# A change to a kernel

A Trainium2 kernel in Tile. Each change is traced through the code before it is run; then its result is given, and at the end why.

## The inputs

From the reference program:

~~~python
D_MODEL = 1024
BATCH = 1
SEQ = 128
DEPTH = 2
DEC_BATCH = 1
DEC_SEQ = 512
PAST_LEN = 128
GRID_W = 64
N_MIXERS = 2
N_ATTN_LAYERS = (DEPTH + 1) // 2
N_REC_LAYERS = DEPTH // 2
N_HEADS = 16
N_KV_HEADS = 4
HEAD_DIM = D_MODEL // N_HEADS
AXIS_DIM = HEAD_DIM // 2
ATTN_WIDTH = N_HEADS * HEAD_DIM
KV_WIDTH = N_KV_HEADS * HEAD_DIM
Q_BLOCK = 128
ROPE_THETA = 10000.0
REC_EXPAND = 128
N_REC_HEADS = D_MODEL // REC_EXPAND
REC_DK = REC_EXPAND
REC_DV = D_MODEL // N_REC_HEADS
REC_KEY_WIDTH = N_REC_HEADS * REC_DK
REC_VAL_WIDTH = N_REC_HEADS * REC_DV
CHUNK = 16
NORM_EPS = 1e-6
LN_EPS = 1e-5
DEEPNORM_ALPHA = (2.0 * DEPTH) ** 0.25
DEEPNORM_BETA = (8.0 * DEPTH) ** -0.25
kernel_name = "hybrid_gqa_hgrn2_diffusion_step"
_drawn_inputs = setup_inputs
def setup_inputs(seed: int = 0) -> dict:
    key = jax.random.key(seed)
    ks = jax.random.split(key, 20)
    f32 = jnp.float32
    attn_in_w = 2 * ATTN_WIDTH + 2 * KV_WIDTH
    rec_in_w = 3 * REC_KEY_WIDTH + 2 * REC_VAL_WIDTH
    return {
        'x_prompt': jax.random.normal(ks[0], (BATCH, SEQ, D_MODEL), f32),
        'x_sample': jax.random.normal(ks[1], (DEC_BATCH, DEC_SEQ, D_MODEL), f32),
        'cache_k': jax.random.normal(ks[2], (DEC_BATCH, N_ATTN_LAYERS, PAST_LEN, N_KV_HEADS, HEAD_DIM), f32),
        'cache_v': jax.random.normal(ks[3], (DEC_BATCH, N_ATTN_LAYERS, PAST_LEN, N_KV_HEADS, HEAD_DIM), f32),
        'state_rec': 0.5 * jax.random.normal(ks[4], (DEC_BATCH, N_REC_LAYERS, 2, N_REC_HEADS, REC_DK, REC_DV), f32),
        'c': jax.random.normal(ks[5], (DEC_BATCH, D_MODEL), f32),
        'c_ctx': jax.random.normal(ks[6], (D_MODEL,), f32),
        'ada_w': 0.3 * D_MODEL ** -0.5 * jax.random.normal(ks[7], (DEPTH, D_MODEL, 3 * D_MODEL), f32),
        'ada_b': 0.02 * jax.random.normal(ks[8], (DEPTH, 3 * D_MODEL), f32),
        'attn_w_in': D_MODEL ** -0.5 * jax.random.normal(ks[9], (N_ATTN_LAYERS, D_MODEL, attn_in_w), f32),
        'attn_q_gain': 1.0 + 0.05 * jax.random.normal(ks[10], (N_ATTN_LAYERS, HEAD_DIM), f32),
        'attn_k_gain': 1.0 + 0.05 * jax.random.normal(ks[11], (N_ATTN_LAYERS, HEAD_DIM), f32),
        'attn_w_out': DEEPNORM_BETA * ATTN_WIDTH ** -0.5 * jax.random.normal(ks[12], (N_ATTN_LAYERS, ATTN_WIDTH, D_MODEL), f32),
        'rec_w_in': D_MODEL ** -0.5 * jax.random.normal(ks[13], (N_REC_LAYERS, D_MODEL, rec_in_w), f32),
        'rec_lower_bounds': 0.1 * jax.random.normal(ks[14], (DEPTH, 2, REC_KEY_WIDTH), f32),
        'rec_norm_gain': 1.0 + 0.05 * jax.random.normal(ks[15], (N_REC_LAYERS, REC_DV), f32),
        'rec_w_out': DEEPNORM_BETA * REC_VAL_WIDTH ** -0.5 * jax.random.normal(ks[16], (N_REC_LAYERS, REC_VAL_WIDTH, D_MODEL), f32),
        'ln_gain': 1.0 + 0.05 * jax.random.normal(ks[17], (DEPTH, D_MODEL), f32),
        'ln_bias': 0.02 * jax.random.normal(ks[18], (DEPTH, D_MODEL), f32),
    }
def setup_inputs(seed=0):
    import zlib
    import numpy as np
    out = dict(_drawn_inputs(seed))
    spreads = {}
    factors = {'cache_k': 8.0,
     'cache_v': 8.0,
     'state_rec': 8.0,
     'attn_q_gain': 8.0,
     'attn_w_out': 5.79,
     'rec_norm_gain': 28.04}
    for name, (base, spread) in spreads.items():
        noise = np.random.default_rng([zlib.crc32(name.encode()), seed]).standard_normal(out[name].shape)
        drawn = base * np.exp(spread * noise) if base else spread * noise
        out[name] = jnp.asarray(drawn.astype(out[name].dtype))
    for name, factor in factors.items():
        out[name] = (out[name] * factor).astype(out[name].dtype)
    return out
~~~

## The kernel

This version passes the check below. Parts that the changes do not touch are left out, as marked.

~~~python
import math
from collections import deque
from contextlib import ExitStack
import numpy as np
import concourse.bass as bass
import concourse.tile as tile
from concourse import mybir
from concourse._compat import with_exitstack
F32 = mybir.dt.float32
F32R = mybir.dt.float32r
U8 = mybir.dt.uint8
AF = mybir.ActivationFunctionType
ALU = mybir.AluOpType
AX = mybir.AxisListType
P = 128
D = 1024
KT = D // P
TS = 4
TT = 5
NT = TT * P
CW = 256
NH = 16
NKV = 4
HD = 64
RH = 8
GRID_W = 64
ROPE_THETA = 10000.0
# ... lines 28 to 43 stand in the diff
def view(t, off, dims):
    base = t[:]
    return bass.AP(base.tensor, base.offset + off, [list(base.ap[0])] + [list(d) for d in dims])
class Side:
    def __init__(self, *items):
        self.items = list(items)
    def step(self):
        while self.items:
# ... lines 52 to 66 left out
def weave(main, side, ratio):
    acc = 0.0
    for _ in main:
        acc += ratio
        while acc >= 1.0:
            acc -= 1.0
            side.step()
def drain(gen):
    for _ in gen:
        pass
@with_exitstack
def hybrid_step(ctx: ExitStack, tc: tile.TileContext, a: dict, o: dict):
    nc = tc.nc
    PSUM = bass.MemoryType.PSUM
    def pool(name, bufs, **kw):
        return tc.tile_pool(name=name, bufs=bufs, **kw)
    const = ctx.enter_context(pool("const", 1))
    tiny = ctx.enter_context(pool("tiny", 4))
    rawp = ctx.enter_context(pool("rawp", 3))
    dram = ctx.enter_context(pool("dram", 1, space=bass.MemoryType.DRAM))
    pools = {}
    def bank2(name):
        return pools["b2"].tile([P, 2, 512], F32, tag="b2", name=name)
    def bank1(name):
        if "b1" not in pools:
            return bank2(name)[:, 0, :]
        return pools["b1"].tile([P, 512], F32, tag="b1", name=name)
    class Phase:
        def __init__(self, n2, n1):
            self.st = ExitStack()
            if n2:
                pools["b2"] = self.st.enter_context(pool("b2", n2, space=PSUM))
            pools.pop("b1", None)
            if n1:
                pools["b1"] = self.st.enter_context(pool("b1", n1, space=PSUM))
        def close(self):
            self.st.close()
# ... lines 104 to 108 left out
    ident = const.tile([P, P], F32, name="ident")
    nc.scalar.dma_start(ident, a["ident"])
    sel = const.tile([P, 2], F32, name="sel")
    nc.scalar.dma_start(sel, a["sel"])
    adab = const.tile([P, 2, 3, KT], F32, name="adab")
    nc.scalar.dma_start(adab, a["ada_b"])
    nc.vector.tensor_scalar(adab[:, :, 1, :], adab[:, :, 1, :], 1.0, None, ALU.add)
    identr = const.tile([P, P], F32R, name="identr")
# ... lines 117 to 135 stand in the diff
            raw = (raw0 if start else rawp).tile([P, 1024], F32, tag="raw", name="raw")
            nc.sync.dma_start(raw, piece(src))
            ahead.append((src, raw))
    def piece(src):
        name, c, i = src
        return a[name][c][:, i * 1024:(i + 1) * 1024]
    def split_piece(hi, lo, src, lo_eng=None):
        pump()
        got, raw = ahead.popleft()
        assert got == src, (got, src)
        nc.scalar.copy(hi, raw)
        (lo_eng or nc.gpsimd).tensor_tensor(lo, raw, hi.bitcast(F32), ALU.subtract)
        pump()
    LEAD_LO = [(nc.gpsimd, nc.vector)[i] for i in LEAD]
    rings = []
    turn = {"whi": 0, "wlo": 0}
    def wtile(shape, dt, tag, name):
        ring = rings[turn[tag] % len(rings)]
        turn[tag] += 1
        return ring.tile(shape, dt, tag=tag, name=name)
    class Weights:
        def __init__(self, name, c, engs=None):
            self.h, self.l = [], []
            for i in range(2):
                hi = wtile([P, 1024], F32R, tag="whi", name="whi")
                lo = wtile([P, 1024], F32R, tag="wlo", name="wlo")
                split_piece(hi, lo, (name, c, i), engs and engs[i])
                self.h.append(hi[:].rearrange("p (k n) -> p k n", k=4))
                self.l.append(lo[:].rearrange("p (k n) -> p k n", k=4))
        def hi(self, k):
            return self.h[k // 4][:, k % 4, :]
        def lo(self, k):
            return self.l[k // 4][:, k % 4, :]
    def take(src):
        pump()
        got, raw = ahead.popleft()
# ... lines 172 to 174 left out
    def ada_mms(ps, layer, c, i):
        raw = take((f"ada_w{layer}", c, i))
        for q in range(4):
            nc.tensor.matmul(ps[32 * q:32 * q + 32, :CW], sil[:, 4 * i + q, :], raw[:, q * CW:(q + 1) * CW],
                             start=(i == 0), stop=(i == 1))
        pump()
    def ada_row(ps):
        row = rowp.tile([P, CW], F32, tag="row", name="row")
        nc.vector.tensor_copy(row, ps[:, :CW])
        return row
    def ada_out(layer, c, row):
        part, c4 = divmod(c, 4)
        ps = bank1("adaps2")
        for j in range(2):
            nc.tensor.matmul(ps[:, 2 * j:2 * j + 2], row[:, j * P:(j + 1) * P], sel, start=True, stop=True)
        src = ps[:, :4].rearrange("p (a b) -> p a b", a=2)
# ... lines 191 to 196 left out
        def spread():
            ps2 = bank1("gateps")
# ... lines 199 to 204 left out
    def ada_gen(chunks):
# ... lines 206 to 224 left out
    def feat_mms(ps, w, mt, j, hhi, hlo):
        c, t = slice(mt * P, (mt + 1) * P), slice(*HALVES[j])
        for k in range(KT):
            nc.tensor.matmul(ps[:, :320], w.hi(k)[:, c], hhi[:, k, t], start=(k == 0), stop=False)
            nc.tensor.matmul(ps[:, :320], w.hi(k)[:, c], hlo[:, k, t], start=False, stop=False)
            nc.tensor.matmul(ps[:, :320], w.lo(k)[:, c], hhi[:, k, t], start=False, stop=(k == KT - 1))
    def tok_gen(out, w, tt, hhi, hlo):
        t = slice(tt * P, (tt + 1) * P)
        for k in range(KT):
            nc.tensor.matmul(out, hhi[:, k, t], w.hi(k), start=(k == 0), stop=False)
            nc.tensor.matmul(out, hhi[:, k, t], w.lo(k), start=False, stop=False)
            nc.tensor.matmul(out, hlo[:, k, t], w.hi(k), start=False, stop=(k == KT - 1))
            if k % 4 == 3:
                yield
    def halves(t):
        return t.rearrange("p (a b) -> p a b", a=2)
    xd = [a["xs"][tt * P:(tt + 1) * P, :] for tt in range(TS)] + [a["xp"]]
    x1d = [dram.tile([P, D], F32, name=f"x1d{tt}") for tt in range(TT)]
    yd = [o["ys"][tt * P:(tt + 1) * P, :] for tt in range(TS)] + [o["yp"]]
# ... lines 244 to 250 stand in the diff
    GATES1 = [(1, 8 + i) for i in range(4)]
# ... lines 252 to 259 stand in the diff
        order.extend(ada_pieces(ADA_B[c]))
    order.extend(ada_pieces(ADA_B[3]))
    order.extend(("attn_w_out", nh, i) for nh, i in PIECES)
    order.extend(("rec_w_in", h, SECTION[i]) for h in range(RH) for i in range(5))
    order.extend(ada_pieces(GATES1))
    order.extend(("rec_w_out", nh, i) for nh, i in PIECES)
    gate = [None, None]
    left = ctx.enter_context(ExitStack())
# ... lines 268 to 270 left out
    def rpool(name, bufs):
        return right.enter_context(pool(name, bufs, side="right"))
    hp = lpool("hp", 1)
    hhi = hp.tile([P, KT, NT], F32R, tag="hhi", name="hhi")
    hlo = hp.tile([P, KT, NT], F32R, tag="hlo", name="hlo")
    gsp = lpool("gsp", 1)
    xt = gsp.tile([P, TT, D], F32, tag="gs", name="xt")
    gate[0] = gsp.tile([P, 2, D], F32, tag="gate", name="gate0")
    qtab = rpool("qtab", 1)
    cosq = qtab.tile([P, TS, HD], F32, name="cosq")
    sinq = qtab.tile([P, TS, HD], F32, name="sinq")
    qg = qtab.tile([P, HD], F32, name="qg")
    r0 = ExitStack()
    raw0 = r0.enter_context(pool("raw0", RAW_START, side="right"))
    pq = ExitStack()
    prep = pq.enter_context(pool("prep", 1))
# ... lines 287 to 308 stand in the diff
            nc.gpsimd.dma_start(g, a[nm].to_broadcast((P, HD)))
# ... lines 310 to 343 stand in the diff
    KC = 768
    kk = kvp.tile([P, NKV, KC], F32R, name="kk")
    klo = kvp.tile([P, 2, KC], F32R, name="klo")
    VW = 3 * HD
    vv = kvp.tile([P, 6, NKV, VW], F32R, name="vv")
    UNITS = ((0, 2), (2, 2), (4, 1))
# ... lines 350 to 356 stand in the diff
        nc.scalar.activation(sq[:, :w], ps[:, :w], AF.Square)
        ss = tiny.tile([P, 8], F32, tag="ss", name="ss")
        nc.vector.tensor_reduce(ss[:, :4 * n], view(sq, 0, [[HD, 4 * n], [1, HD]]), AX.X, ALU.add)
        rstd = tiny.tile([P, 8], F32, tag="rstd", name="rstd")
        if root:
            nc.scalar.activation(rstd[:, :4 * n], ss[:, :4 * n], AF.Sqrt, bias=eps[:, 0:1], scale=1.0 / HD)
            nc.vector.reciprocal(rstd[:, :4 * n], rstd[:, :4 * n])
        else:
            rsqrt(rstd[:, :4 * n], ss[:, :4 * n], 1.0 / HD, NORM_EPS)
        return rstd
    def rms_apply(ps, n, rstd):
        w = n * CW
        qn = prep.tile([P, 2 * CW], F32, tag="qn", name="qn")
# ... lines 370 to 378 stand in the diff
            return r
        u = prep.tile([P, 2 * CW], F32, tag="u", name="u")
        nc.gpsimd.tensor_tensor(heads4(u[:, :w], n), heads4(qn[:, :w], n),
                                view(sin, tt0 * HD, [[HD, n], [0, 4], [1, HD]]), ALU.mult)
        nc.vector.tensor_tensor(heads4(r[:, :w], n), heads4(qn[:, :w], n),
                                view(cos, tt0 * HD, [[HD, n], [0, 4], [1, HD]]), ALU.mult)
        nc.vector.tensor_tensor(view(r, 0, [[32, 8 * n], [16, 2], [1, 16]]),
                                view(r, 0, [[32, 8 * n], [16, 2], [1, 16]]),
                                view(u, 16, [[32, 8 * n], [-16, 2], [1, 16]]), ALU.add)
        return r
    def split_k(r, n, col):
        s2 = prep.tile([P, 1024], F32R, tag="s2", name="s2", bufs=2)
        sl = rtab.tile([P, 2 * CW], F32R, tag="sl", name="sl", bufs=2)
        nc.scalar.copy(view(s2, 0, [[P, 4 * n], [HD, 2], [1, HD]]), view(r, 0, [[HD, 4 * n], [0, 2], [1, HD]]))
        nc.vector.tensor_tensor(view(sl, 0, [[HD, 4 * n], [1, HD]]), view(r, 0, [[HD, 4 * n], [1, HD]]),
                                view(s2, 0, [[P, 4 * n], [1, HD]]).bitcast(F32), ALU.subtract)
        def back():
            for i in range(n):
                ps, ps2 = bank_any("kps"), bank_any("kps2")
                pr, pr2 = ps.bitcast(F32R), ps2.bitcast(F32R)
                for kv in range(NKV):
                    s = i * 512 + kv * P
                    nc.tensor.transpose(pr[:, kv * P:(kv + 1) * P], s2[:, s:s + P], identr)
                for j in range(2):
                    s = i * CW + j * P
                    nc.tensor.transpose(pr2[:, j * P:(j + 1) * P], sl[:, s:s + P], identr)
                c = slice(col + i * P, col + (i + 1) * P)
                nc.scalar.copy(kk[:, :, c], ps.rearrange("p (a b) -> p a b", a=NKV))
                nc.vector.tensor_copy(klo[:, :, c], ps2[:, :2 * P].rearrange("p (a b) -> p a b", a=2))
        return back
    def split_v(src, slot, n):
        for i in range(n):
            c = src[:, i * CW:(i + 1) * CW].rearrange("p (h d) -> p h d", h=NKV)
            mid = vv[:, slot + i, :, HD:2 * HD]
            nc.scalar.copy(mid, c)
            for e in (0, 2):
                nc.vector.tensor_tensor(vv[:, slot + i, :, e * HD:(e + 1) * HD], c, mid.bitcast(F32), ALU.subtract)
    def q_split(r, tt0, n, odd, X, alloc):
        s2 = prep.tile([P, 1024], F32R, tag="s2", name="qs2", bufs=2)
        rv = view(r, 0, [[HD, 4 * n], [1, HD]])
        hv = view(s2, HD * odd, [[P, 4 * n], [1, HD]])
        nc.scalar.copy(hv, rv)
        nc.vector.tensor_tensor(view(s2, HD * (1 - odd), [[P, 4 * n], [1, HD]]), rv, hv.bitcast(F32), ALU.subtract)
        def back(i):
            pt = alloc("qps")
            pr = pt[:].bitcast(F32R)
            for h in range(4):
                s = i * 512 + h * P
                nc.tensor.transpose(pr[:, h * P:(h + 1) * P], s2[:, s:s + P], identr)
            c0 = (tt0 + i) * P
            nc.scalar.copy(X[:, :, c0:c0 + P], pt[:].rearrange("p (a b) -> p a b", a=4))
        return back
    def tok_unit(w, tt0, n, name):
        ps = bank1(name)
# ... lines 433 to 435 left out
    def q_gen(c, X):
# ... lines 437 to 440 left out
        for tt0, n in UNITS:
# ... lines 442 to 448 left out
            qn = rms_apply(ps, n, rstd)
            r = rope_apply(qn, tt0, n, cosq, sinq, qg)
            yield
            pend = (q_split(r, tt0, n, c % 2, X, bank1), n)
        yield
        for i in range(pend[1]):
            pend[0](i)
# ... lines 456 to 528 stand in the diff
        nc.tensor.matmul(out, X[base:base + HD, h, t0:t0 + P], klo[base:base + HD, c // 2, k0:k1], start=False, stop=True)
    def split_pt(ps, w):
        phi = sm.tile([P, 512], F32R, tag="ph", name="ph", bufs=2)
        plo = sm.tile([P, 512], F32R, tag="pl", name="pl", bufs=2)
        nc.scalar.copy(phi[:, :w], ps[:, :w])
        defer(D_LO, lambda: nc.vector.tensor_tensor(plo[:, :w], ps[:, :w], phi[:, :w].bitcast(F32), ALU.subtract))
        return phi, plo
    later = []
# ... lines 537 to 546 left out
        for _, fn in due:
# ... lines 548 to 552 left out
    def av_out(pot, gt):
        t = sm.tile([P, CW], F32, tag="av", name="av", bufs=2)
        dims = gt.shape[1:]
        for j in range(2):
            own, other = slice(HD * j, HD * (j + 1)), slice(HD * (1 - j), HD * (2 - j))
            pc = slice(j * CW, (j + 1) * CW)
            nc.scalar.copy(t[own, :], pot[other, pc])
# ... lines 560 to 567 stand in the diff
            X = Xs[c]
            psc = bank2("pscp")
            for h in range(4):
                score_mms(psc[:, 0, h * P:(h + 1) * P], X, c, h, TS * P, 640, 768)
            nm = tiny.tile([P, 4], F32, tag="nm", name="nmp")
            nc.vector.tensor_reduce(nm, psc[:, 0, :].rearrange("p (a b) -> p a b", a=4), AX.X, ALU.max, negate=True)
            p = st["p"] = prob_tile("pp")
            su = tiny.tile([P, 4], F32, tag="su", name="sup")
# ... lines 576 to 578 left out
            def scale():
                rs = tiny.tile([P, 4], F32, tag="rc", name="rcp")
                nc.vector.reciprocal(rs, su)
                nc.gpsimd.tensor_tensor(view(p, 0, [[P, 4], [1, P]]), view(p, 0, [[P, 4], [1, P]]),
                                        view(rs, 0, [[1, 4], [0, P]]), ALU.mult)
            defer(D_SCALE, scale)
        def trans():
            pt = bank1("ptp")
            for h in range(4):
                nc.tensor.transpose(pt[:, h * P:(h + 1) * P], st["p"][:, h * P:(h + 1) * P], ident)
# ... lines 589 to 595 stand in the diff
                av_mms(pot[:, j * CW + pr * P:j * CW + (pr + 1) * P], 5, c, j, phi[:, hs], plo[:, hs], True, True)
            av_out(pot, gs[:, 2 * c:2 * c + 2, 512:])
        return c, [front], [trans, None, None, apply]
    live = {}
    front_of = [0]
    back_of = [0]
    def sample_unit(c, h, qh):
        j = h % 2
        ps, pts = {}, {}
        def front(i):
# ... lines 606 to 613 left out
            def scale():
                rs = tiny.tile([P, 4], F32, tag="rc", name="rc")
                nc.vector.reciprocal(rs[:, 0:1], su[:, 0:1])
                nc.gpsimd.tensor_scalar(p, p, rs[:, 0:1], 1.0, ALU.mult, ALU.mult)
            defer(D_SCALE, scale)
        def trans(k0, m):
            pt = bank1("pt")
            for i in range(m):
                for q in range(2):
                    nc.tensor.transpose(pt[:, i * 256 + q * P:i * 256 + (q + 1) * P],
                                        ps[q][:, (k0 + i) * P:(k0 + i + 1) * P], ident)
# ... lines 625 to 631 stand in the diff
                s = slice(i * 256, (i + 1) * 256)
                av_mms(pot[:, j * CW:(j + 1) * CW], k0 + i, c, j, phi[:, s], plo[:, s], k0 + i == 0, k0 + i == 4)
            if j == 1 and k0 == 4:
                av_out(pot, gs[:, 2 * c + h // 2, qh * 256:(qh + 1) * 256])
        return c, [lambda: front(0), lambda: front(1)], [lambda: trans(0, 2), lambda: trans(2, 2), lambda: apply(0, 2),
                                                        lambda: trans(4, 1), lambda: apply(2, 2), None, lambda: apply(4, 1)]
    def att_gen(side):
# ... lines 639 to 643 left out
        def fronts(u):
            if u >= len(units):
                return []
            c, fr, _ = units[u]
# ... lines 648 to 657 left out
        for u in range(len(units)):
            back_of[0] = units[u][0]
            fr = fronts(u + AHEAD)
            for n, b in enumerate(units[u][2]):
# ... lines 662 to 664 left out
                if n in (1, 3) and fr:
                    run(fr.pop(0))
                    yield
            for f in fr:
                run(f)
# ... lines 670 to 675 stand in the diff
            hi = wpool.tile([P, 1024], F32R, tag=f"wohi{nh}{i}", name="wohi")
            lo = wpool.tile([P, 1024], F32R, tag=f"wolo{nh}{i}", name="wolo")
            wo[nh, i] = tuple(t[:].rearrange("p (k n) -> p k n", k=2) for t in (hi, lo))
            split_piece(hi, lo, ("attn_w_out" if layer == 0 else "rec_w_out", nh, i), (nc.gpsimd, nc.vector)[i % 2])
            yield
    def split_act(dst_hi, dst_lo, src, eng=None):
        nc.scalar.copy(dst_hi, src)
        (eng or nc.vector).tensor_tensor(dst_lo, src, dst_hi.bitcast(F32), ALU.subtract)
    def split_gs(ks):
        for k in ks:
            split_act(hhi[:, k, :], hlo[:, k, :], gs[:, k, :], nc.gpsimd)
            yield
    ws = ExitStack()
    woa, wr = [], []
    def prefetch_gen():
        wb.close()
        pq.close()
        wr.append(lpool("wr", 2))
        woa.append(ws.enter_context(pool("woa", 1)))
        yield from wo_gen(0, PIECES[:2], woa[0])
# ... lines 696 to 709 stand in the diff
    wr = wr[0]
    rings[:] = [wr]
    ph = Phase(4, 0)
    h1p = rpool("h1p", 1)
    h1lo = h1p.tile([P, KT, NT], F32R, tag="h1lo", name="h1lo")
    cs = ExitStack()
    lnp = cs.enter_context(pool("lnp", 1, side="right"))
    wob = cs.enter_context(pool("wob", 1, side="right"))
    def out_mms(ps, tt, nh, ghi, glo, ks=range(KT)):
        t = slice(tt * P, (tt + 1) * P)
        for k in ks:
            hi, lo = wo[nh, k // 2]
# ... lines 722 to 724 left out
    class Norm:
        def __init__(self, layer, tt, ps=None):
# ... lines 727 to 734 left out
            self.st = tiny.tile([P, 2, 6], F32, tag="st", name="st")
        def half(self, nh):
# ... lines 737 to 762 left out
    drain(split_gs(range(6, 8)))
    h1hi = gsp.tile([P, KT, NT], F32R, tag="gs", name="h1hi")
    drain(wo_gen(0, PIECES[2:], wob))
# ... lines 766 to 775 left out
        for ft in range(KT):
# ... lines 777 to 802 left out
            hi = wr.tile([P, 1024], F32R, tag="whi", name="rhi")
            lo = wr.tile([P, 1024], F32R, tag="wlo", name="rlo")
# ... lines 805 to 879 left out
    for tt, nh in ((0, 0), (1, 0), (0, 1), (1, 1), (2, 0), (2, 1), (3, 0), (3, 1), (4, 0), (4, 1)):
# ... lines 881 to 897 left out
    ghi = hp.tile([P, KT, NT], F32R, tag="hhi", name="ghi")
    glo = hp.tile([P, KT, NT], F32R, tag="hlo", name="glo")
# ... lines 900 to 906 left out
    mst = g1.tile([P, 7, P], F32, tag="kt", name="mst")
# ... lines 908 to 958 left out
        kt = g1.tile([P, D], F32, tag="kt", name="kt")
# ... lines 960 to 984 left out
        on = g1.tile([P, NT], F32, tag="on", name="on")
        ss = tiny.tile([P, 8], F32, tag="ss", name="sso")
# ... lines 987 to 1004 left out
        side = Side(("g", gla_gen(*last))) if last else Side()
# ... lines 1006 to 1009 left out
    outs = {}
    def tail_gen():
        yield from ada_gen(GATES1)
        w1 = gsp.tile([P, 5, 1024], F32R, tag="gs", name="w1")
        w2 = h1p.tile([P, 5, 1024], F32R, tag="h1lo", name="w2")
        w3 = g2.tile([P, 2, 1024], F32R, tag="A", name="w3")
        slots = [w1[:, i, :] for i in range(5)] + [w2[:, i, :] for i in range(5)] + [w3[:, i, :] for i in range(2)]
        for n, (nh, i) in enumerate(PIECES):
            if n < 6:
                hi, lo = slots[2 * n], slots[2 * n + 1]
            else:
                hi = wr.tile([P, 1024], F32R, tag="whi", name="whi")[:]
                lo = wr.tile([P, 1024], F32R, tag="wlo", name="wlo")[:]
# ... lines 1023 to 1025 left out
        for tt in range(2):
# ... lines 1027 to 1031 left out
    side = Side(("t", tail_gen()))
# ... lines 1033 to 1045 left out
    for tt in range(TT):
# ... lines 1047 to 1057 left out
def _constants():
    n = TS * P
    rows = np.repeat(np.arange(n // GRID_W, dtype=np.float32), GRID_W)
# ... lines 1061 to 1064 left out
    cos = np.cos(np.concatenate([ar, ar, ac, ac], axis=-1))
    sin = np.sin(np.concatenate([ar, -ar, ac, -ac], axis=-1))
# ... lines 1067 to 1078 left out
def _chunks(w, c=CW):
    k, n = w.shape
    return w.reshape(k // P, P, n // c, c).transpose(2, 1, 0, 3).reshape(n // c, P, -1)
def _layout(inputs):
    g = {k: np.asarray(v) for k, v in inputs.items()}
    r = _constants()
    r["xs"], r["xp"] = g["x_sample"][0], g["x_prompt"][0]
    r["cond"] = np.stack([g["c"][0], g["c_ctx"]]).reshape(2, KT, P).transpose(2, 1, 0)
    r["ada_w0"], r["ada_w1"] = _chunks(g["ada_w"][0]), _chunks(g["ada_w"][1])
    r["ada_b"] = g["ada_b"].reshape(2, 3, KT, P).transpose(3, 0, 1, 2)
# ... lines 1089 to 1094 stand in the diff
    r["lb"] = g["rec_lower_bounds"].reshape(2, 2, RH, P).transpose(3, 0, 1, 2)
    r["norm_gain"] = g["rec_norm_gain"].reshape(P, 1)
    r["ln_c0"] = np.stack([g["ln_gain"][0], g["ln_bias"][0]]).reshape(2, KT, P).transpose(2, 0, 1)
    r["ln_g"], r["ln_b"] = g["ln_gain"], g["ln_bias"]
    return {k: np.ascontiguousarray(v) for k, v in r.items()}
def kernel(**inputs):
# ... lines 1101 to 1116 left out
~~~

## The check

Each version is built for the chip and then run in the instruction-level simulator with its race detector on. The run must end, and the outputs must be finite and agree with the reference within bounds. A version can fail by a data race, a semaphore race, a deadlock, NaN or inf, wrong values, a read of memory that it has not written, or a refusal by the build. The simulator fills memory that was never written with NaN and refuses most reads of bytes that still belong to an earlier tile. Tile gives a tile its slot at its first write; tiles of one tag take their slots in the order in which the code first writes them, while other ready work may be reordered; a deadlock over slots is found when the kernel is built.

## Change 1, to the kernel above

~~~diff
--- before.py
+++ after.py
@@ -28,16 +28,16 @@
 NORM_EPS = 1e-6
 LN_EPS = 1e-5
 ADA_CUT = (3, 6, 9)
-X_AT = 1
 ALPHA = 4.0 ** 0.25
 HALVES = ((0, 320), (320, 640))
 RAW_AHEAD = 2
-KEEP = 1
 LEAD = (1, 1)
 RAW_START = 8
+EARLY = 2
 H_DVE = (6, 7)
 D_SCALE = 2
 D_LO = 1
+ROOT = False
 SIDE_T = 2.2
 SIDE_B = 0.5
 SIDE_L1 = 0.6
@@ -117,19 +117,19 @@
     nc.vector.tensor_copy(identr, ident)
     eps = const.tile([P, 1], F32, name="eps")
     nc.vector.memset(eps, NORM_EPS)
-    mhalf = const.tile([P, 8], F32, name="mhalf")
+    mhalf = const.tile([P, NKV * TT], F32, name="mhalf")
     nc.vector.memset(mhalf, -0.5)
     shsc = [const.tile([P, 2, KT, 2], F32, name=f"shsc{i}") for i in range(2)]
     def rsqrt(out, in_, scale, eps):
         n = in_.shape[-1]
-        t = tiny.tile([P, 8], F32, tag="rs", name="rs_t")
+        t = tiny.tile([P, NKV * TT], F32, tag="rs", name="rs_t")
         nc.vector.tensor_scalar(t[:, :n], in_, scale, eps, ALU.mult, ALU.add)
         nc.gpsimd.tensor_tensor(out, t[:, :n], mhalf[:, :n], ALU.pow)
     ahead = deque()
     order = deque()
     def pump():
         while order:
-            start = order[0][0] == "ada_w0" and order[0][1] < 8
+            start = order[0] in FIRST
             if len(ahead) >= (RAW_START if start else RAW_AHEAD):
                 break
             src = order.popleft()
@@ -244,7 +244,6 @@
     def pieces(name, c, n=2):
         return [(name, c, i) for i in range(n)]
     PIECES = [(nh, i) for nh in range(2) for i in range(4)]
-    START = [4 * part + c4 for c4 in range(4) for part in range(2)]
     ADA = [(0, 8 + i) for i in range(4)] + [(1, i) for i in range(8)]
     ADA_AT = (0,) + ADA_CUT + (len(ADA),)
     ADA_B = [ADA[ADA_AT[n]:ADA_AT[n + 1]] for n in range(4)]
@@ -252,8 +251,11 @@
     def ada_pieces(part):
         return [p for l, c in part for p in pieces(f"ada_w{l}", c)]
     SECTION = (3, 0, 1, 2, 4)
-    order.extend(ada_pieces([(0, c) for c in START]))
-    for c in (4, 5, 0, 6, 7, 8, 9):
+    for c4 in range(4):
+        order.extend(ada_pieces([(0, 4 * part + c4) for part in range(2)]))
+        order.append(("attn_kv", 0, c4))
+    FIRST = set(order)
+    for c in (0, 6, 7, 8, 9):
         order.extend(pieces("attn_w_in", c))
     for c in range(3):
         order.extend(pieces("attn_w_in", c + 1))
@@ -287,22 +289,25 @@
     wb = ExitStack()
     wpb = wb.enter_context(pool("wpb", 2))
     wa = ExitStack()
-    ph = Phase(2, 3)
-    pop = ph.st.enter_context(pool("pop", 1, space=PSUM))
+    ph = Phase(0, 3)
+    pst = ExitStack()
+    pacc = pst.enter_context(pool("pacc", 1, space=PSUM))
     spin = [0]
     def bank_any(name):
+        if not pop:
+            return bank1(name)[:]
+        n = spin[0] % 6
         spin[0] += 1
-        n = spin[0] % 6
-        if n in (0, 3):
+        if n < 2:
             return bank2(name)[:, 0, :]
-        return pop.tile([P, 512], F32, tag="po", name=name)[:] if n == 5 else bank1(name)[:]
+        return pop[0].tile([P, 512], F32, tag="po", name=name)[:] if n == 2 else bank1(name)[:]
     rtab = wa.enter_context(pool("rtab", 1))
-    wpa = wa.enter_context(pool("wpa", 3))
-    rings[:] = [wpb, wpa, wpa, wpb, wpa]
+    wpa = wa.enter_context(pool("wpa", 2))
+    rings[:] = [wpb, wpa]
     cosk = rtab.tile([P, TS, HD], F32, name="cosk")
     sink = rtab.tile([P, TS, HD], F32, name="sink")
     kg = rtab.tile([P, HD], F32, name="kg")
-    with pool("xin", 1) as xin, pool("hsc", 2) as hsc:
+    with pool("xin", 1) as xin:
         rope = xin.tile([P, 2, TS, HD], F32, name="rope")
         nc.gpsimd.dma_start(rope, a["rope"])
         for g, nm in ((qg, "q_gain"), (kg, "k_gain")):
@@ -310,34 +315,61 @@
         nc.vector.tensor_scalar(qg, qg, 1.0 / math.sqrt(HD), None, ALU.mult)
         for t, r, g in ((cosq, 0, qg), (sinq, 1, qg), (cosk, 0, kg), (sink, 1, kg)):
             nc.gpsimd.tensor_tensor(t, rope[:, r], view(g, 0, [[0, TS], [1, HD]]), ALU.mult)
+        h32 = xin.tile([P, KT, NT], F32, name="h32")
+        def flip(tt):
+            t = slice(tt * P, (tt + 1) * P)
+            for half in range(2):
+                ps = bank1("xps")[:]
+                for f in range(4):
+                    ft = 4 * half + f
+                    nc.tensor.transpose(ps[:, f * P:(f + 1) * P], xt[:, tt, ft * P:(ft + 1) * P], ident)
+                dst, src = h32[:, 4 * half:4 * half + 4, t], ps.rearrange("p (a b) -> p a b", a=4)
+                (nc.vector.tensor_copy, nc.scalar.copy)[half](dst, src)
         def modulate(ft):
-            ps, ps2 = bank_any("xps"), bank_any("xps2")
-            for tt in range(TS):
-                nc.tensor.transpose(ps[:, tt * P:(tt + 1) * P], xt[:, tt, ft * P:(ft + 1) * P], ident)
-            nc.tensor.transpose(ps2[:, :P], xt[:, TS, ft * P:(ft + 1) * P], ident)
-            h = hsc.tile([P, NT], F32, tag="h", name="h")
-            for s, (ins, outs) in enumerate(((ps[:], h[:, :512]), (ps2[:, :P], h[:, 512:]))):
-                nc.vector.tensor_scalar(outs, ins, shsc[0][:, 1, ft, s:s + 1], shsc[0][:, 0, ft, s:s + 1],
+            h = h32[:, ft, :]
+            for s, c in enumerate((slice(0, 512), slice(512, NT))):
+                nc.vector.tensor_scalar(h[:, c], h[:, c], shsc[0][:, 1, ft, s:s + 1], shsc[0][:, 0, ft, s:s + 1],
                                         ALU.mult, ALU.add)
             nc.scalar.copy(hhi[:, ft, :], h)
             (nc.gpsimd, nc.vector)[ft in H_DVE].tensor_tensor(hlo[:, ft, :], h, hhi[:, ft, :].bitcast(F32), ALU.subtract)
-        rows = deque()
-        for n, c in enumerate(START):
-            ps = bank_any("adaps")
-            for i in range(2):
-                ada_mms(ps, 0, c, i)
-                if n == X_AT and i == 0:
-                    for tt in range(TT):
-                        nc.sync.dma_start(xt[:, tt, :], xd[tt])
-            if rows:
-                ada_out(*rows.popleft())
-            rows.append((0, c, ada_row(ps)))
-            if n >= 2:
-                modulate(n - 2)
-        ada_out(*rows.popleft())
-        first_w = Weights("attn_w_in", 4, LEAD_LO)
-        modulate(6)
-        modulate(7)
+        for tt in range(TT):
+            nc.sync.dma_start(xt[:, tt, :], xd[tt])
+        pump()
+        for tt in range(TT):
+            flip(tt)
+        acc = [pacc.tile([P, 512], F32, tag=f"acc{tt}", name=f"acc{tt}") for tt in range(TT)]
+        wkv = []
+        def kv_split(i):
+            hi = wtile([P, 1024], F32R, tag="whi", name="kvhi")
+            lo = wtile([P, 1024], F32R, tag="wlo", name="kvlo")
+            split_piece(hi, lo, ("attn_kv", 0, i), LEAD_LO[i % 2])
+            wkv.append((hi, lo))
+        def kv_mms(ft):
+            hi, lo = (w[:, ft % 2 * 512:(ft % 2 + 1) * 512] for w in wkv[ft // 2])
+            for tt in range(TT):
+                t = slice(tt * P, (tt + 1) * P)
+                nc.tensor.matmul(acc[tt], hhi[:, ft, t], hi, start=(ft == 0), stop=False)
+                nc.tensor.matmul(acc[tt], hhi[:, ft, t], lo, start=False, stop=False)
+                nc.tensor.matmul(acc[tt], hlo[:, ft, t], hi, start=False, stop=(ft == KT - 1))
+        for c4 in range(4):
+            if c4:
+                kv_mms(2 * c4 - 2)
+            rows = []
+            for part in range(2):
+                ps = bank1("adaps")
+                for i in range(2):
+                    ada_mms(ps, 0, 4 * part + c4, i)
+                rows.append(ada_row(ps))
+            if c4:
+                kv_mms(2 * c4 - 1)
+            for part in range(2):
+                ada_out(0, 4 * part + c4, rows[part])
+            modulate(2 * c4)
+            modulate(2 * c4 + 1)
+            kv_split(c4)
+        first_w = Weights("attn_w_in", 0, LEAD_LO)
+        kv_mms(6)
+        kv_mms(7)
     r0.close()
     gs = gsp.tile([P, KT, NT], F32, tag="gs", name="gs")
     kvp = rpool("kvp", 1)
@@ -350,7 +382,7 @@
     def heads4(t, n):
         return t.rearrange("p (n h d) -> p n h d", n=n, h=4)
     def rms_prep(ps, n):
-        return rms_apply(ps, n, rms_stat(ps, n, True))
+        return rms_apply(ps, n, rms_stat(ps, n, ROOT))
     def rms_stat(ps, n, root=False):
         w = n * CW
         sq = prep.tile([P, 2 * CW], F32, tag="sq", name="sq")
@@ -370,9 +402,10 @@
         nc.vector.tensor_tensor(view(qn, 0, [[HD, 4 * n], [1, HD]]), ps[:, :w].rearrange("p (h d) -> p h d", d=HD),
                                 view(rstd, 0, [[1, 4 * n], [0, HD]]), ALU.mult)
         return qn
-    def rope_apply(qn, tt0, n, cos, sin, g):
+    def rope_apply(qn, tt0, n, cos, sin, g, r=None):
         w = n * CW
-        r = prep.tile([P, 2 * CW], F32, tag="r", name="r")
+        if r is None:
+            r = prep.tile([P, 2 * CW], F32, tag="r", name="r")
         if tt0 == TS:
             nc.vector.tensor_tensor(view(r, 0, [[HD, 4 * n], [1, HD]]), view(qn, 0, [[HD, 4 * n], [1, HD]]),
                                     view(g, 0, [[0, 4 * n], [1, HD]]), ALU.mult)
@@ -456,73 +489,94 @@
             yield
     xq = [rpool("xq0", 1)]
     Xs = {0: xq[0].tile([P, 4, NT], F32R, tag="X", name="X0")}
-    def lead_in():
+    def open_rest():
+        pst.close()
+        pools["b2"] = ph.st.enter_context(pool("b2", 2, space=PSUM))
+        pop.append(ph.st.enter_context(pool("pop", 1, space=PSUM)))
+    pop = []
+    def lead_in(att):
         backs = deque()
-        ws = {}
-        def settle(keep):
-            while len(backs) > keep:
+        ws = {0: first_w}
+        def settle():
+            while backs:
                 backs.popleft()()
-        ck = prep.tile([P, 2 * CW], F32, tag="r", name="ck")
-        nc.scalar.dma_start(ck[:, :CW], a["cache_k"])
-        backs.append(split_k(ck, 1, 0))
-        cv = prep.tile([P, 2 * CW], F32, tag="u", name="cv")
-        nc.scalar.dma_start(cv[:, :CW], a["cache_v"])
-        split_v(cv[:, :CW], 0, 1)
-        seq = [4, 5, 0, 6, 7, 8, 9]
-        ws[4] = first_w
-        for n, ch in enumerate(seq):
-            if n + 1 < len(seq):
-                ws[seq[n + 1]] = Weights("attn_w_in", seq[n + 1], LEAD_LO)
+        rk = rtab.tile([P, NKV * TT], F32, name="rk")
+        def k_stats():
+            ss = rtab.tile([P, NKV * TT], F32, name="ssk")
+            for tt0, m in UNITS:
+                t = kr[tt0] = rtab.tile([P, m * CW], F32, tag=f"kr{tt0}", name="kr")
+                for i in range(m):
+                    nc.scalar.activation(t[:, i * CW:(i + 1) * CW], acc[tt0 + i][:, :CW], AF.Square)
+                nc.vector.tensor_reduce(ss[:, NKV * tt0:NKV * (tt0 + m)], t[:].rearrange("p (h d) -> p h d", d=HD), AX.X, ALU.add)
+            rsqrt(rk, ss, 1.0 / HD, NORM_EPS)
+        def k_norm():
+            for tt0, m in UNITS:
+                for i in range(m):
+                    tt = tt0 + i
+                    nc.vector.tensor_tensor(view(kr[tt0], i * CW, [[HD, NKV], [1, HD]]),
+                                            acc[tt][:, :CW].rearrange("p (h d) -> p h d", d=HD),
+                                            view(rk, NKV * tt, [[1, NKV], [0, HD]]), ALU.mult)
+        def k_rope(n):
+            tt0, m = UNITS[n]
+            rope_apply(kr[tt0], tt0, m, cosk, sink, kg, kr[tt0])
+            if tt0 == TS:
+                nc.gpsimd.dma_start(o["new_k"], kr[tt0])
+        def k_split(n):
+            tt0, m = UNITS[n]
+            backs.append(split_k(kr[tt0], m, P * (tt0 + 1)))
+        def v_job(tt):
+            v = acc[tt][:, CW:]
+            if tt == TS:
+                vf = prep.tile([P, 2 * CW], F32, tag="u", name="vf")
+                nc.scalar.copy(vf[:, :CW], v)
+                nc.gpsimd.dma_start(o["new_v"], vf[:, :CW])
+            split_v(v, tt + 1, 1)
+        def q_job(n):
+            tt0, m = UNITS[n]
+            r = rope_apply(rms_prep(q0[n], m), tt0, m, cosq, sinq, qg)
+            back = q_split(r, tt0, m, 0, Xs[0], bank_any)
+            backs.append(lambda: [back(i) for i in range(m)])
+        ck = prep.tile([P, CW], F32, tag="ck", name="ck")
+        nc.scalar.dma_start(ck, a["cache_k"])
+        cv = prep.tile([P, CW], F32, tag="cv", name="cv")
+        nc.scalar.dma_start(cv, a["cache_v"])
+        ws[6] = Weights("attn_w_in", 6, LEAD_LO)
+        w = ws.pop(0)
+        q0, kr = [], {}
+        for n, (tt0, m) in enumerate(UNITS):
+            ps = bank_any("pmm")
+            for i in range(m):
+                drain(tok_gen(ps[:, i * CW:(i + 1) * CW], w, tt0 + i, hhi, hlo))
+            q0.append(ps)
+            if n == 0:
+                k_stats()
+                for tt in range(TT):
+                    v_job(tt)
+                k_norm()
+            else:
+                k_rope(n - 1)
+        open_rest()
+        k_rope(2)
+        split_v(cv, 0, 1)
+        later = [lambda n=n: q_job(n) for n in range(3)] + [lambda: backs.append(split_k(ck, 1, 0))]
+        later += [lambda n=n: k_split(n) for n in range(3)]
+        step = 0
+        for ch in range(6, 10):
+            if ch < 9:
+                ws[ch + 1] = Weights("attn_w_in", ch + 1, LEAD_LO)
             w = ws.pop(ch)
-            if ch >= 6:
-                for mt in range(2):
-                    for j, (t0, t1) in enumerate(HALVES):
-                        ps = bank_any("gps")
-                        feat_mms(ps, w, mt, j, hhi, hlo)
-                        settle(max(0, len(backs) - 1))
-                        nc.scalar.activation(gs[:, 2 * (ch - 6) + mt, t0:t1], ps[:, :320], AF.Silu)
-                continue
-            for tt0, n in UNITS:
-                ps = bank_any("pmm")
-                for i in range(n):
-                    drain(tok_gen(ps[:, i * CW:(i + 1) * CW], w, tt0 + i, hhi, hlo))
-                settle(KEEP)
-                if ch == 4:
-                    r = rope_apply(rms_prep(ps, n), tt0, n, cosk, sink, kg)
-                    if tt0 == TS:
-                        nc.gpsimd.dma_start(o["new_k"], r[:, :CW])
-                    backs.append(split_k(r, n, P * (tt0 + 1)))
-                elif ch == 5:
-                    if tt0 == TS:
-                        vf = prep.tile([P, 2 * CW], F32, tag="u", name="vf")
-                        nc.scalar.copy(vf[:, :CW], ps[:, :CW])
-                        nc.gpsimd.dma_start(o["new_v"], vf[:, :CW])
-                    split_v(ps[:, :n * CW], tt0 + 1, n)
-                else:
-                    r = rope_apply(rms_prep(ps, n), tt0, n, cosq, sinq, qg)
-                    back = q_split(r, tt0, n, 0, Xs[0], bank_any)
-                    backs.append(lambda back=back, n=n: [back(i) for i in range(n)])
-    lead_in()
-    wa.close()
-    rings[:] = [wpb]
-    sm = rpool("sm", 4)
-    xq.append(rpool("xq1", 1))
-    lbr = const.tile([P, 2, 2, RH], F32, name="lbr")
-    nc.scalar.dma_start(lbr, a["lb"])
-    lbt = const.tile([P, 2, RH], F32, name="lbt")
-    omlb = const.tile([P, 2, RH], F32, name="omlb")
-    mx = const.tile([P, 2, RH], F32, name="mx")
-    nc.vector.tensor_tensor(mx, lbr[:, 0], lbr[:, 1], ALU.max)
-    for i in range(2):
-        nc.vector.tensor_tensor(lbr[:, i], lbr[:, i], mx, ALU.subtract)
-    nc.scalar.activation(lbr, lbr, AF.Exp)
-    nc.vector.tensor_tensor(mx, lbr[:, 0], lbr[:, 1], ALU.add)
-    nc.vector.reciprocal(mx, mx)
-    for i in range(2):
-        nc.vector.tensor_tensor(lbr[:, i], lbr[:, i], mx, ALU.mult)
-    nc.vector.tensor_tensor(lbt, lbr[:, 0], lbr[:, 1], ALU.add)
-    nc.vector.tensor_tensor(lbt, lbt, lbr[:, 0], ALU.subtract)
-    nc.vector.tensor_scalar(omlb, lbt, -1.0, 1.0, ALU.mult, ALU.add)
+            for mt in range(2):
+                for j, (t0, t1) in enumerate(HALVES):
+                    ps = bank_any("gps")
+                    feat_mms(ps, w, mt, j, hhi, hlo)
+                    step += 1
+                    if step % 2 or not later:
+                        settle()
+                    if step % 2 and later:
+                        later.pop(0)()
+                    if step > 16 - EARLY:
+                        next(att)
+                    nc.scalar.activation(gs[:, 2 * (ch - 6) + mt, t0:t1], ps[:, :320], AF.Silu)
     def score_mms(out, X, c, h, t0, k0, k1):
         base = HD * (c % 2)
         nc.tensor.matmul(out, X[:, h, t0:t0 + P], kk[:, c, k0:k1], start=True, stop=False)
@@ -560,8 +614,14 @@
             nc.vector.tensor_tensor(t[own, :], pot[own, pc], t[own, :], ALU.add)
         tv = t[:].rearrange("p (a b) -> p a b", a=2) if len(dims) == 2 else t[:]
         nc.gpsimd.tensor_tensor(gt, tv, gt, ALU.mult)
+    sm0 = rpool("sm0", 3)
+    probs = [(sm0, 3)]
+    nprob = [-1]
     def prob_tile(name):
-        return sm.tile([P, NT], F32, tag="p", name=name, bufs=6)
+        ring = [p for p, n in probs for _ in range(n)]
+        nprob[0] += 1
+        p = ring[nprob[0] % len(ring)]
+        return p.tile([P, NT], F32, tag="p", name=name, bufs=dict(probs)[p])
     def prompt_unit(c):
         st = {}
         def front():
@@ -589,7 +649,7 @@
             st["s"] = split_pt(pt, 512)
         def apply():
             phi, plo = st["s"]
-            pot = pop.tile([P, 512], F32, tag="po", name="potp")
+            pot = pop[0].tile([P, 512], F32, tag="po", name="potp")
             for h in (0, 2, 1, 3):
                 pr, j = divmod(h, 2)
                 hs = slice(h * P, (h + 1) * P)
@@ -625,7 +685,7 @@
             pts[k0] = split_pt(pt, m * 256)
         def apply(k0, m):
             if j == 0 and k0 == 0:
-                live["po"] = pop.tile([P, 512], F32, tag="po", name="pot")
+                live["po"] = pop[0].tile([P, 512], F32, tag="po", name="pot")
             pot = live["po"]
             phi, plo = pts[k0]
             for i in range(m):
@@ -670,6 +730,30 @@
                 yield
         while later:
             tick()
+    side = Side()
+    att = att_gen(side)
+    lead_in(att)
+    wa.close()
+    rings[:] = [wpb]
+    sm = rpool("sm", 4)
+    probs.append((sm, 4))
+    xq.append(rpool("xq1", 1))
+    lbr = const.tile([P, 2, 2, RH], F32, name="lbr")
+    nc.scalar.dma_start(lbr, a["lb"])
+    lbt = const.tile([P, 2, RH], F32, name="lbt")
+    omlb = const.tile([P, 2, RH], F32, name="omlb")
+    mx = const.tile([P, 2, RH], F32, name="mx")
+    nc.vector.tensor_tensor(mx, lbr[:, 0], lbr[:, 1], ALU.max)
+    for i in range(2):
+        nc.vector.tensor_tensor(lbr[:, i], lbr[:, i], mx, ALU.subtract)
+    nc.scalar.activation(lbr, lbr, AF.Exp)
+    nc.vector.tensor_tensor(mx, lbr[:, 0], lbr[:, 1], ALU.add)
+    nc.vector.reciprocal(mx, mx)
+    for i in range(2):
+        nc.vector.tensor_tensor(lbr[:, i], lbr[:, i], mx, ALU.mult)
+    nc.vector.tensor_tensor(lbt, lbr[:, 0], lbr[:, 1], ALU.add)
+    nc.vector.tensor_tensor(lbt, lbt, lbr[:, 0], ALU.subtract)
+    nc.vector.tensor_scalar(omlb, lbt, -1.0, 1.0, ALU.mult, ALU.add)
     wo = {}
     def wo_gen(layer, pieces, wpool):
         for nh, i in pieces:
@@ -696,14 +780,12 @@
     def q_next(c):
         Xs[c] = xq[c % 2].tile([P, 4, NT], F32R, tag="X", name=f"X{c}")
         yield from q_gen(c, Xs[c])
-    items = []
     for c in range(1, 4):
-        items.append((f"q{c}", q_next(c), lambda c=c: front_of[0] >= c - 1))
-        items.append(("a", ada_gen(ADA_B[c - 1])))
-    items.append(("a", ada_gen(ADA_B[3]), lambda: back_of[0] == 3))
-    items += [("w", prefetch_gen()), ("s", split_gs(range(6)), lambda: back_of[0] == 3)]
-    side = Side(*items)
-    weave(att_gen(side), side, SIDE_B)
+        side.items.append((f"q{c}", q_next(c), lambda c=c: front_of[0] >= c - 1))
+        side.items.append(("a", ada_gen(ADA_B[c - 1])))
+    side.items.append(("a", ada_gen(ADA_B[3]), lambda: back_of[0] == 3))
+    side.items += [("w", prefetch_gen()), ("s", split_gs(range(6)), lambda: back_of[0] == 3)]
+    weave(att, side, SIDE_B)
     side.finish()
     ph.close()
     right.close()
@@ -1089,6 +1171,7 @@
     r["attn_w_in"], r["attn_w_out"] = _chunks(g["attn_w_in"][0]), _chunks(g["attn_w_out"][0], 512)
     r["rec_w_in"], r["rec_w_out"] = _chunks(g["rec_w_in"][0], P), _chunks(g["rec_w_out"][0], 512)
     r["rec_w_in"] = r["rec_w_in"].reshape(5, RH, P, D).transpose(1, 2, 0, 3).reshape(RH, P, -1)
+    r["attn_kv"] = _chunks(g["attn_w_in"][0][:, D:D + 512], 512)
     r["q_gain"], r["k_gain"] = g["attn_q_gain"], g["attn_k_gain"]
     r["cache_k"], r["cache_v"] = g["cache_k"].reshape(P, CW), g["cache_v"].reshape(P, CW)
     r["state"] = g["state_rec"][0, 0]
~~~

### Trace

1. Hunks in order.
   - Constants: `X_AT` and `KEEP` go; `EARLY = 2` and `ROOT = False` come.
   - `mhalf` and tag `rs` widen from 8 to 20 columns. `pump` tests `order[0] in FIRST`.
   - `order`: four `attn_kv` pieces are interleaved with ada chunks; chunks 4 and 5 of `attn_w_in` leave.
   - PSUM: `Phase(0, 3)` plus `pacc` (tags acc0..acc4); `b2` and `pop` open later. `wpa` 3 to 2 buffers; rings `[wpb, wpa]`.
   - Start-up: `h32`, `flip`, in-place `modulate`, `kv_split`, `kv_mms`.
   - `rope_apply` takes an optional output. `lead_in` is rewritten and advances `att`. Probability tiles are split over `sm0` (3) and `sm` (4).
   - `sm`, `xq1` and the lb code move later; side items are appended later; `_layout` gains `attn_kv`.

2. PSUM banks. b1 has 3 and pacc 5 tags of 2 KiB each: 8 banks, exactly full. `pst.close()` drops 5; `b2` takes 2x2 and `pop` 1, again 8. pacc was opened last, so it is closed from the top of the stack. Does any code need `b2` or `pop` before `open_rest`? `flip`, `adaps` and `adaps2` use `bank1`, and the q0 tiles take `if not pop: return bank1(name)[:]`. `pop = []` runs before `lead_in` is called, and no earlier line calls `bank_any`.

3. Raw order. Per c4 the queue holds (c4,0),(c4,1),(4+c4,0),(4+c4,1), then `("attn_kv",0,c4)`. The loop takes four through `ada_mms` and then runs `kv_split(c4)`: the same order for c4 = 0, 1 and 3. Next come `attn_w_in` 0, then 6, 7, 8, 9, matching `first_w`, `ws[6]` and `ws[ch + 1]`. The assert in `split_piece` holds. All 20 FIRST pieces are consumed before `r0.close()`.

4. kv weights. `_chunks(..., 512)` of a [1024, 512] slice gives (1, 128, 4096); piece i holds k-tiles 2i and 2i+1, 512 columns each. `kv_mms(ft)` picks `wkv[ft // 2]`, half `ft % 2`. Columns 1024..1535 are old chunks 4 (k) and 5 (v), so `acc[:, :CW]` is k and the rest is v. Each acc group owns a whole bank with `start=(ft == 0)`; a start in another bank clears nothing here, since the Trainium skill's PSUM page limits the clear to the bank and quadrants written.

5. Modulation order. c4 = 0: rows 0 and 4, `ada_out` for both, then `modulate(0)` and `modulate(1)`, whose shift and scale columns are 2*c4 and 2*c4+1. c4 = 1 issues `kv_mms(0)` and `kv_mms(1)`; c4 = 3 issues 4 and 5; 6 and 7 follow. Each has its hhi/hlo tile and its wkv written earlier. `h32` is filled for all tt before the loop, and its in-place `tensor_scalar` has identical input and output patterns.

6. Weight slots. Each tag has 2+2 slots, alternating wpb and wpa. The wkv pieces fill four; `first_w` takes those of wkv 0 and 1, whose last readers `kv_mms(0..3)` come earlier in code. `ws[6]` takes wkv 2 and 3, read last by `kv_mms(7)`, also earlier. `ws[7]` takes `first_w`'s, released after the q0 matmuls. No cycle.

7. k path. Squares go into `kr`, are reduced to `ss[:, 4*tt0:4*(tt0+m)]` (0..8, 8..16, 16..20: all 20 columns), and `rsqrt` uses 20 columns of the widened tiles. `k_norm` overwrites `kr` after the reduction reads it. Could in-place rope damage its input? The GpSimd line computes `u` from `qn` first, the DVE line then overwrites with cos, and the add reads `u`. Tile orders that write after the GpSimd read, so old values reach `u`. The prompt branch only multiplies by the gain. GpSimd touches only SBUF here.

8. b1 after q0. The three q0 tiles hold all b1 slots. Step 1: spin 0, b2; `q_job(0)`. Step 2: spin 1, b2. Step 3: spin 2, pop; settle runs two backs at spins 3 and 4, both b1, before `q_job(1)` is written. Does the second back wait on a reader that comes later in code? Under strict rotation it needs q0[1], which `q_job(1)` releases. That job needs sq, qn, r, u (free after `q_job(0)`) and the second `s2` slot; it does not need the back. Step 4 takes spin 5, b1, whose old owner q0[2] is read by `q_job(2)`. That job's `s2` waits for the backs of job 0, which wait only on `q_job(1)`. The chain ends, and those ready ACT, DVE and Pool instructions can be scheduled ahead. No circular wait.

9. Late steps. `later` has 7 entries, popped at steps 1, 3, ..., 13. X0 is finished by the settle at 7, the cache k by the one at 9. `k_split(2)` is popped at 13; at 14 `not later` is true, so `settle()` writes kk columns 640..767. `next(att)` runs at 15 and 16 (`step > 14`), so chunk-0 fronts see complete `X0`, `kk` and `klo`. The local `later` shadows the outer one only inside `lead_in`; `defer` uses the outer list.

10. Early fronts. They call `prob_tile`, which uses only sm0 while `probs` has one entry: indices 0 and 1. After `sm` joins, index 2 is still sm0 and 3..6 are sm: seven consistent slots. Could two advances reach `split_pt`, where `sm` is not yet bound? Lines 639 to 643 and 648 to 657 are left out; the printed loop reaches backs only after the leading fronts. A sample unit has two fronts, but the unit order and `AHEAD` are unseen. It remains a small risk.

11. Bytes per partition.
   - Start-up: rawp 12288, hp 40960, gsp 28672, qtab 2304, raw0 32768, prep 18432, wpb 16384, rtab about 11680, wpa 16384, xin 22528: 202400.
   - Lead-in: raw0 and xin leave; kvp 36864, xq0 10240 and sm0 7680 enter: 201888.
   - After `wa.close()`: minus 28064, plus sm 20480 and xq1 10240: 204544.
   - Against about 208 KiB that leaves about 8 KB for const, tiny, rowp and sil. Printed const is about 2 KB, the visible tiny tags about 1.5 KB; rowp and sil are in left-out lines. The total cannot be formed, but plausible sizes fit.

12. Other operands. `split_v` and `k_norm` each have one PSUM input on VectorE, which the Trainium skill's PSUM page allows. `cv` and `ck` have their own tags, so `u` and `r` do not clash with them. `new_k` gets [P, 256] as before, and only after rope. The acc readers `k_stats`, `v_job` and `k_norm` all precede `open_rest`, so b2 and pop tiles wait for their release.

13. Weighing. No certain fault appears. The riskiest new access is the early front reading kk's prompt columns, closed by `if step % 2 or not later: settle()` at step 14. Residual risks are the space margin and the unseen head of `att_gen`. The forecast is a pass.

Verdict before the run: it passes the check (chance of passing: 79 in 100).

### Result

The version passed the check.

## Why change 1 passed

A near version deadlocked:

~~~text
DeadlockException: Deadlock detected!
Tile whi_905 (needed by I-907, InstTensorCopy from kernel.py::145) is waiting for a slot of tag 'whi' (without tag= or offset=, a tile's tag is its name) of pool 'wpa' (bufs=3); all of that tag's slots are held by whi_518, whi_577, whi_583.
Tile r_650 (needed by I-653, InstTensorTensor from kernel.py::414) is waiting for a slot of tag 'r' (without tag= or offset=, a tile's tag is its name) of pool 'prep' (bufs=1); all of that tag's slots are held by ck_573.
[cut]
~~~

From that version to this one (the hunks that bear on the fault; 11 others are left out):

~~~diff
--- before.py
+++ after.py
@@ -402,7 +403,8 @@
                                 view(rstd, 0, [[1, 4 * n], [0, HD]]), ALU.mult)
         return qn
-    def rope_apply(qn, tt0, n, cos, sin, g):
+    def rope_apply(qn, tt0, n, cos, sin, g, r=None):
         w = n * CW
-        r = prep.tile([P, 2 * CW], F32, tag="r", name="r")
+        if r is None:
+            r = prep.tile([P, 2 * CW], F32, tag="r", name="r")
         if tt0 == TS:
             nc.vector.tensor_tensor(view(r, 0, [[HD, 4 * n], [1, HD]]), view(qn, 0, [[HD, 4 * n], [1, HD]]),
@@ -493,16 +495,34 @@
         pop.append(ph.st.enter_context(pool("pop", 1, space=PSUM)))
     pop = []
-    def lead_in():
+    def lead_in(att):
         backs = deque()
         ws = {0: first_w}
-        def settle(keep):
-            while len(backs) > keep:
+        def settle():
+            while backs:
                 backs.popleft()()
-        def k_job(tt):
-            settle(KEEP)
-            r = rope_apply(rms_prep(acc[tt][:, :CW], 1), tt, 1, cosk, sink, kg)
-            if tt == TS:
-                nc.gpsimd.dma_start(o["new_k"], r[:, :CW])
-            backs.append(split_k(r, 1, P * (tt + 1), acc[tt]))
+        rk = rtab.tile([P, NKV * TT], F32, name="rk")
+        def k_stats():
+            ss = rtab.tile([P, NKV * TT], F32, name="ssk")
+            for tt0, m in UNITS:
+                t = kr[tt0] = rtab.tile([P, m * CW], F32, tag=f"kr{tt0}", name="kr")
+                for i in range(m):
+                    nc.scalar.activation(t[:, i * CW:(i + 1) * CW], acc[tt0 + i][:, :CW], AF.Square)
+                nc.vector.tensor_reduce(ss[:, NKV * tt0:NKV * (tt0 + m)], t[:].rearrange("p (h d) -> p h d", d=HD), AX.X, ALU.add)
+            rsqrt(rk, ss, 1.0 / HD, NORM_EPS)
+        def k_norm():
+            for tt0, m in UNITS:
+                for i in range(m):
+                    tt = tt0 + i
+                    nc.vector.tensor_tensor(view(kr[tt0], i * CW, [[HD, NKV], [1, HD]]),
+                                            acc[tt][:, :CW].rearrange("p (h d) -> p h d", d=HD),
+                                            view(rk, NKV * tt, [[1, NKV], [0, HD]]), ALU.mult)
+        def k_rope(n):
+            tt0, m = UNITS[n]
+            rope_apply(kr[tt0], tt0, m, cosk, sink, kg, kr[tt0])
+            if tt0 == TS:
+                nc.gpsimd.dma_start(o["new_k"], kr[tt0])
+        def k_split(n):
+            tt0, m = UNITS[n]
+            backs.append(split_k(kr[tt0], m, P * (tt0 + 1)))
         def v_job(tt):
             v = acc[tt][:, CW:]
@@ -514,18 +534,14 @@
         def q_job(n):
             tt0, m = UNITS[n]
-            settle(KEEP)
             r = rope_apply(rms_prep(q0[n], m), tt0, m, cosq, sinq, qg)
             back = q_split(r, tt0, m, 0, Xs[0], bank_any)
             backs.append(lambda: [back(i) for i in range(m)])
-        ck = prep.tile([P, 2 * CW], F32, tag="r", name="ck")
-        nc.scalar.dma_start(ck[:, :CW], a["cache_k"])
-        cv = prep.tile([P, 2 * CW], F32, tag="u", name="cv")
-        nc.scalar.dma_start(cv[:, :CW], a["cache_v"])
+        ck = prep.tile([P, CW], F32, tag="ck", name="ck")
+        nc.scalar.dma_start(ck, a["cache_k"])
+        cv = prep.tile([P, CW], F32, tag="cv", name="cv")
+        nc.scalar.dma_start(cv, a["cache_v"])
         ws[6] = Weights("attn_w_in", 6, LEAD_LO)
         w = ws.pop(0)
-        q0 = []
-        jobs = {0: [lambda: v_job(0), lambda: k_job(0), lambda: v_job(1), lambda: k_job(1)],
-                1: [lambda: v_job(2), lambda: k_job(2), lambda: v_job(3), lambda: k_job(3)],
-                2: [lambda: v_job(4), lambda: k_job(4), lambda: q_job(0)]}
+        q0, kr = [], {}
         for n, (tt0, m) in enumerate(UNITS):
             ps = bank_any("pmm")
@@ -533,9 +549,17 @@
                 drain(tok_gen(ps[:, i * CW:(i + 1) * CW], w, tt0 + i, hhi, hlo))
             q0.append(ps)
-            for job in jobs[n]:
-                job()
-        settle(0)
+            if n == 0:
+                k_stats()
+                for tt in range(TT):
+                    v_job(tt)
+                k_norm()
+            else:
+                k_rope(n - 1)
         open_rest()
-        later = [lambda: q_job(1), lambda: q_job(2), lambda: backs.append(split_k(ck, 1, 0)), lambda: split_v(cv[:, :CW], 0, 1)]
+        k_rope(2)
+        split_v(cv, 0, 1)
+        later = [lambda n=n: q_job(n) for n in range(3)] + [lambda: backs.append(split_k(ck, 1, 0))]
+        later += [lambda n=n: k_split(n) for n in range(3)]
+        step = 0
         for ch in range(6, 10):
             if ch < 9:
~~~

The build could most easily have broken at the cache tile's slot. The rule comes from Tile: tiles of one tag are first written in code order, and a slot frees only after its tile's last access.

In the near version, `ck = prep.tile([P, 2 * CW], F32, tag="r", name="ck")` took the single `r` slot of `prep`, while its reader, `split_k(ck, 1, 0)`, moved to the third place of four in `later`, behind every `k_job`. The message shows the wait: `r_650` needs tag `r`, held by `ck_573`. The return path is likely tag `s2`: the copy that reads `ck` needs an `s2` tile written after those of the k jobs, and those need `r`. The wait of `whi_905` on `wpa` is likely downstream. `cv` sat on tag `u` and its reader was delayed too, but `split_v` as printed writes only `vv`, so that reader needs no slot queued behind a later tile.

The passing version gives `ck` and `cv` their own tags and writes k's rope into `kr[tt0]`. Within `lead_in`, `prep`'s `r` then serves q jobs alone, and each one's last readers are issued inside `q_split`.

In the original kernel the lines `tag="r", name="ck"` were harmless, because `split_k(ck, 1, 0)` followed immediately, before any other `r`.

On a chip. No chip run of this version is shown, and a pass in the simulator leaves that open.

The trace in hindsight. Step 12 closes the deciding point ("have their own tags, so `u` and `r` do not clash with them"), but in one clause, without asking what would deadlock otherwise. Step 8 supplies the rest: `r` is free after `q_job(0)`, and the s2/b1 chain ends. Step 13 ranks the early front as riskiest instead.

Step 11 is false in "visible tiny tags about 1.5 KB": rs 80, ss 32, rstd 32, nm, su and rc 16 each, st 48 make 240 bytes, times 4 is 960 (1280 if each is padded to 32). Its main sums, 202400, 201888 and 204544, recount correctly.

Step 10 rests on left-out lines for what each `next(att)` runs, step 11 for rowp and sil. The pass settles both doubts.

To carry over. When a change delays the reader of a tile that shares a one-buffer tag, check whether that reader now needs a slot queued behind a later tile of the same tag; give the early tile its own tag's slot or keep its reader first.
